# A change to a kernel

A Trainium2 kernel in raw Bass for eight cores. Each change is traced through the code before it is run; then its result is given, and at the end why.

## The inputs

From the reference program:

~~~python
D_MODEL = 1024
BATCH = 8
SEQ = 2048
DEPTH = 4
DEC_BATCH = 128
DEC_SEQ = 4
PAST_LEN = 16384
PAGE_SIZE = 128
W_A = D_MODEL
N_BLK_A = 8
BLK_A = W_A // N_BLK_A
W_B = D_MODEL
CONV_A = 4
CONV_B = 3
LRU_C = 8.0
ALPHA = (2.0 * DEPTH) ** 0.25
BETA = (8.0 * DEPTH) ** -0.25
LN_EPS = 1e-6
N_IN = 2 * W_A + 4 * W_B + 2 * D_MODEL
SPLITS = (W_A, 2 * W_A, 2 * W_A + W_B, 2 * W_A + 2 * W_B, 2 * W_A + 3 * W_B,
          2 * W_A + 4 * W_B, 2 * W_A + 4 * W_B + D_MODEL)
kernel_name = "hybrid_rglru_shortconv_adaln_deepnorm_step"
def setup_inputs(seed: int = 0) -> dict:
    key = jax.random.key(seed)
    ks = jax.random.split(key, 24)
    nrm = jax.random.normal
    f32 = jnp.float32
    a0 = jax.random.uniform(ks[12], (DEPTH, W_A), f32, 0.9, 0.999)
    return {
        "x_prompt": nrm(ks[0], (BATCH, SEQ, D_MODEL), f32),
        "x_sample": nrm(ks[1], (DEC_BATCH, DEC_SEQ, D_MODEL), f32),
        "state_rglru_h": 0.5 * nrm(ks[2], (DEPTH, DEC_BATCH, W_A), f32),
        "state_rglru_conv": nrm(ks[3], (DEPTH, DEC_BATCH, CONV_A - 1, W_A), f32),
        "state_sconv": 0.5 * nrm(ks[4], (DEPTH, DEC_BATCH, CONV_B - 1, W_B), f32),
        "c_prompt": nrm(ks[5], (BATCH, D_MODEL), f32),
        "c_sample": nrm(ks[6], (DEC_BATCH, D_MODEL), f32),
        "w_c": 0.5 * D_MODEL ** -0.5 * nrm(ks[7], (DEPTH, D_MODEL, 3 * D_MODEL), f32),
        "b_c": 0.01 * nrm(ks[8], (DEPTH, 3 * D_MODEL), f32),
        "w_in": D_MODEL ** -0.5 * nrm(ks[9], (DEPTH, D_MODEL, N_IN), f32),
        "conv_a_w": CONV_A ** -0.5 * nrm(ks[10], (DEPTH, CONV_A, W_A), f32),
        "conv_a_b": 0.01 * nrm(ks[11], (DEPTH, W_A), f32),
        "w_r": BLK_A ** -0.5 * nrm(ks[13], (DEPTH, N_BLK_A, BLK_A, BLK_A), f32),
        "b_r": 0.01 * nrm(ks[14], (DEPTH, W_A), f32),
        "w_i": BLK_A ** -0.5 * nrm(ks[15], (DEPTH, N_BLK_A, BLK_A, BLK_A), f32),
        "b_i": 0.01 * nrm(ks[16], (DEPTH, W_A), f32),
        "lru_lambda": jnp.log(a0) - jnp.log1p(-a0),
        "conv_b_w": CONV_B ** -0.5 * nrm(ks[17], (DEPTH, CONV_B, W_B), f32),
        "w_a_out": BETA * W_A ** -0.5 * nrm(ks[18], (DEPTH, W_A, D_MODEL), f32),
        "w_b_out": BETA * W_B ** -0.5 * nrm(ks[19], (DEPTH, W_B, D_MODEL), f32),
        "w_o": BETA * D_MODEL ** -0.5 * nrm(ks[20], (DEPTH, D_MODEL, D_MODEL), f32),
        "ln_g": 1.0 + 0.05 * nrm(ks[21], (DEPTH, D_MODEL), f32),
        "ln_b": 0.01 * nrm(ks[22], (DEPTH, D_MODEL), f32),
    }
~~~

## The kernel

This version passes the check below. Parts that the changes do not touch are left out, as marked.

~~~python
import contextlib
import numpy as np
import concourse.bass as bass
import concourse.mybir as mybir
from concourse.bass_utils import run_bass_kernel_spmd
F32 = mybir.dt.float32
BF16 = mybir.dt.bfloat16
AF = mybir.ActivationFunctionType
ALU = mybir.AluOpType
D = 1024
NCH = 8
DEPTH = 4
NCORES = 8
SEQ = 2048
NSB = 16
ST = 4
ALPHA = (2.0 * DEPTH) ** 0.25
LN_EPS = 1e-6
UNITS_PER_LAYER = 45
TW = 1088
NWB = 6
DMA_US = 3.3
class Buf:
    __slots__ = ("name", "w", "rs", "const", "solo")
    def __init__(self, name, solo=False):
        self.name = name
        self.solo = solo
        self.w = None
        self.rs = []
        self.const = False
class Op:
    __slots__ = ("eng", "fn", "deps", "sem", "val", "inc", "cost", "lat", "tbl", "idx", "start", "finish", "dma", "lock", "xfer")
ENGS = ("pe", "act", "dve", "pool", "sp")
SYNC_LAT = 0.08
TBL_SWITCH = 1.3
WINDOW = 100
PRIO_Q = 0.4
HOLD = 8
class Prog:
    def __init__(self, nc, stack):
        self.nc = nc
        self.stack = stack
        self.q = {e: [] for e in ENGS}
        self.esem = {e: stack.enter_context(nc.semaphore("sem_" + e)) for e in ENGS}
        self.dsem = {}
        self.dcnt = {}
        self.finals = []
        self.nops = 0
    def add(self, eng, fn, reads=(), writes=(), dma=None, cost=0.3, lat=0.0, tbl=0, lock=False, xfer=0.0):
        deps = []
        for b in reads:
            if b.w is not None:
                deps.append(b.w)
            if b.solo:
                deps.extend(r for r in b.rs if r.eng != eng)
        for b in writes:
            if b.w is not None:
                deps.append(b.w)
            deps.extend(b.rs)
        op = Op()
        op.eng = eng
        op.fn = fn
        op.cost = cost
        op.lat = lat
        op.tbl = tbl
        op.idx = self.nops
        self.nops += 1
        op.dma = dma
        op.lock = lock
        op.xfer = xfer
        op.start = None
        op.finish = None
        if dma is None:
            op.sem = self.esem[eng]
            op.val = None
            op.inc = 1
        else:
            if dma not in self.dsem:
                self.dsem[dma] = self.stack.enter_context(self.nc.semaphore("dsem_" + dma))
                self.dcnt[dma] = 0
            self.dcnt[dma] += 16
            op.sem = self.dsem[dma]
            op.val = self.dcnt[dma]
            op.inc = 16
        seen = set()
        dl = []
        for d in deps:
            if id(d) not in seen and d is not op:
                seen.add(id(d))
                dl.append(d)
        op.deps = dl
        for b in reads:
            if not b.const:
                b.rs.append(op)
        for b in writes:
            b.w = op
            b.rs = []
        self.q[eng].append(op)
        return op
# ... lines 100 to 209 left out
            def _(e):
                run("pe", e)
            @block.scalar
            def _(e):
                run("act", e)
            @block.vector
            def _(e):
                run("dve", e)
            @block.gpsimd
            def _(e):
                run("pool", e)
            @block.sync
            def _(e):
                run("sp", e)
def bc_last(ap, n):
    return bass.AP(ap.tensor, ap.offset, [list(x) for x in ap.ap] + [[0, n]])
def build_program():
    nc = bass.Bass("TRN2", target_bir_lowering=False, dynamic_dma_scratch_size=8192)
    with contextlib.ExitStack() as stack:
        _build(nc, stack)
    return nc
def _build(nc, stack):
    P = Prog(nc, stack)
    def dram(name, shape, kind):
        return nc.dram_tensor(name, shape, F32, kind=kind).ap()
# ... lines 235 to 246 left out
    def sb(name, shape, dt=F32):
        return stack.enter_context(nc.sbuf_tensor(name, shape, dt))
    def grid(name):
        return [[Buf(f"{name}{c}_{n}") for n in range(3)] for c in range(NCH)]
    X = sb("X", [128, NCH, TW])
    HN = sb("HN", [128, NCH, SEQ + 64], BF16)
    YA = sb("YA", [128, NCH, TW], BF16)
    YB = sb("YB", [128, NCH, TW], BF16)
    MG = sb("MG", [128, NCH, 576], BF16)
    XB, YAB, YBB, MGB = grid("X"), grid("YA"), grid("YB"), grid("MG")
    HNB = [[Buf(f"HN{c}_{n}") for n in range(5)] for c in range(NCH)]
    WB = [sb(f"WB{i}", [128, 2048], BF16) for i in range(NWB)]
    WBB = [Buf(f"WB{i}") for i in range(NWB)]
    WG = sb("WG", [128, 2048], BF16)
    WGB = Buf("WG")
    PRM = sb("PRM", [128, NCH, 64])
    PRMB = Buf("PRM")
    SST = sb("SST", [128, NCH, 96])
    SSTB = [Buf(f"SST{c}") for c in range(NCH)]
    PST = sb("PST", [128, DEPTH, NCH, 6])
    PSTB = [[Buf(f"PST{l}_{c}") for c in range(NCH)] for l in range(DEPTH)]
    MOD = sb("MOD", [128, 2, 24, 17])
    MODB = [[Buf(f"MOD{l}_{u}") for u in range(12)] for l in range(2)]
    SCTb = sb("SCTb", [128, NCH, 17], BF16)
    SCTB = Buf("SCT")
    SH = sb("SH", [128, DEPTH, NCH])
    S1 = sb("S1", [128, DEPTH, NCH])
    HBR = sb("HBR", [128, DEPTH, NCH])
    HBI = sb("HBI", [128, DEPTH, NCH])
    DERB = Buf("DER")
    IDN = sb("IDN", [128, 128])
    IDNB = Buf("IDN")
    ONES = sb("ONES", [128, 128])
    ONESB = Buf("ONES")
    class Ring:
        def __init__(self, name, n, w, dt=F32):
            t = sb(name, [128, n * w], dt)
            self.t = t
            self.ap = [t[:, i * w:(i + 1) * w] for i in range(n)]
            self.b = [Buf(f"{name}{i}") for i in range(n)]
            self.n = n
            self.k = 0
        def next(self):
            i = self.k
            self.k = (i + 1) % self.n
            return self.ap[i], self.b[i]
    RP = {}
    for nm, n in (("AX", 2), ("TZ", 2), ("BX", 2), ("TBZ", 2), ("XA", 2), ("TR", 2), ("TI", 2), ("A", 2), ("CB", 1),
                  ("TAB", 3)):
        wide = 516 if nm in ("AX", "CB") else 512
        narrow = {"AX": 112, "CB": 96, "TAB": 128}.get(nm, 64)
        RP[nm, "p"] = Ring("P" + nm, n, wide)
        RP[nm, "s"] = Ring("S" + nm, 1 if nm == "TAB" else n, narrow)
    RP["XAb", "p"] = Ring("PXAb", 2, 512, BF16)
    RP["XAb", "s"] = Ring("SXAb", 2, 64, BF16)
    RP["R", "p"] = Ring("PR", 1, 512)
    RP["R", "s"] = Ring("SR", 1, 64)
    RP["G", "s"] = Ring("SG", 2, 64)
    LT = sb("LT", [128, 4 * 512])
    LTA = [LT[:, i * 512:(i + 1) * 512] for i in range(4)]
    LTB = [Buf(f"LT{i}") for i in range(4)]
    lt = {"k": 0, "io": 0}
    def next_lt():
        k = lt["k"]
        lt["k"] = (k + 1) % 4
        return LTA[k], LTB[k]
    def next_io():
        k = lt["io"]
        lt["io"] = 1 - k
        return k, LT[:, k * 1024:(k + 1) * 1024], LTB[2 * k:2 * k + 2]
    STA = sb("STA", [128, 4, 12])
    MV = sb("MV", [128, 4, 2])
    RS = sb("RS", [128, 4, 2])
    STB = [Buf(f"ST{i}") for i in range(2)]
    LNR = sb("LNR", [128, 2, 512])
    LNRB = [Buf(f"LNR{i}") for i in range(2)]
    SQF = sb("SQF", [128, 2, 512])
    SQFB = [Buf(f"SQF{i}") for i in range(2)]
    F32R = mybir.dt.float32r
    AXX = mybir.AxisListType.X
    PS = [stack.enter_context(nc.psum_tensor(f"PS{i}", [128, 1024], F32)) for i in range(4)]
    BANKB = [Buf(f"BANK{i}", True) for i in range(8)]
    psn = {p.name for p in PS}
    def bank(i):
        return PS[i // 2][:, (i % 2) * 512:(i % 2) * 512 + 512]
    state = {"n": 0}
    used = [0, 1, 2, 3]
    held = [0, 0, 0, 0]
    def next_pair(hold=0):
        state["n"] += 1
        n = state["n"]
        k = min((i for i in range(4) if held[i] <= n), key=lambda i: used[i])
        used[k] = n + 4
        held[k] = n + hold
        return k
    def parts(t):
        r = [(t % 2, (t % 2) * 512, 512, "p")]
        if t == 1:
            r.append((2, 1024, 64, "s"))
        return r
    def home(t, kind):
        return (t, t * 512) if kind == "p" else (4, SEQ)
    def spread(base, extra):
        out = []
        for i, x in enumerate(base):
            out += x
            out += extra.get(i, [])
        return out
    NST = 4 * DEPTH
    cast = {}
    for l in range(1, DEPTH):
# ... lines 358 to 362 left out
        for u, w in zip(us, where):
            cast.setdefault(w, []).append(("W", u))
    def step(ex, j, *atoms):
        ex[j] = ex.get(j, []) + list(atoms)
    plan = [("IN",), ("H", 0, 0), ("H", 0, 1)]
    plan += [("M", 0, u) for u in (0, 4, 1, 5, 2, 6, 3, 7)]
    plan += [("HE", 0, 0), ("HE", 0, 1), ("RX",)]
    for s in range(NST + 1):
        a, la = s % 4, s // 4
        b, lb = (s - 1) % 4, (s - 1) // 4
        y, ly = (s - 2) % 4, (s - 2) // 4
        ex = {}
# ... lines 375 to 378 left out
        if s == 0:
            step(ex, 4, ("XS",), ("LN0",))
            pass
        if s == 1:
            for i in range(4):
                step(ex, i + 1, ("M", 0, 8 + i))
        l = la + 1
        if l < DEPTH:
            eight = [("M", l, u) for u in (0, 4, 1, 5, 2, 6, 3, 7)]
# ... lines 388 to 393 left out
            for i, m in enumerate(per.get(a, [])):
                step(ex, i * 5 // 8 if s == 2 else 2 * i + 1, m)
        if s >= 2:
            if ly < DEPTH - 1:
                step(ex, -1, ("LA", y, ly))
                step(ex, 5 if s == 2 else 3, ("LB", y, ly))
            elif y < 2:
                step(ex, -1, ("LN", y, ly))
                step(ex, 5, ("Y", y))
            elif s == NST:
                step(ex, 0, ("E", 2, 0))
                step(ex, 2, ("E", 2, 1))
        if s > 2 and lb == 0:
            step(ex, 6, ("X", b))
        elif s > 2:
            for c in range(NCH):
                step(ex, c, ("XL", b, c))
        if a == 0 and la < DEPTH:
            step(ex, 6, ("SL", la))
        if a == 2:
            step(ex, 6, ("SO", la))
        if a == 0 and s > 0:
            step(ex, 4, ("PO", la - 1))
        if a == 0 and la < DEPTH:
            plan += [("G", a, la)]
        plan += ex.get(-1, [])
        for j in range(NCH):
            if s < NST:
                plan += [("A", a, la, j)]
            if s > 0:
                plan += [("BA", b, lb, j), ("BB", b, lb, j)]
            plan += cast.get((s, j), [])
            plan += ex.get(j, [])
        if s > 0:
            plan += [("P3", b, lb, jj) for jj in range(4)]
    plan += [("E", 3, 0), ("E", 3, 1)]
    xsc_d = nc.dram_tensor("xsc", [4, 128, NCH * 512], F32, kind="Internal").ap()
    XSCB = [[Buf(f"XSC{i}_{c}") for c in range(NCH)] for i in range(4)]
    scr_d = nc.dram_tensor("scr", [DEPTH * UNITS_PER_LAYER, 128, 2048], BF16, kind="Internal").ap()
    SCRB = [Buf(f"SCR{i}") for i in range(DEPTH * UNITS_PER_LAYER)]
    def units_of(at):
        k = at[0]
        if k == "M":
            return [(None, at[1] * 12 + at[2])]
        if k == "A":
            return [(at[1], at[2] * UNITS_PER_LAYER + 1 + 3 * at[3] + i) for i in range(3)]
        if k in ("BA", "BB"):
            return [(at[1], at[2] * UNITS_PER_LAYER + 25 + 2 * at[3] + (k == "BB"))]
        if k == "P3":
            return [(at[1], at[2] * UNITS_PER_LAYER + 41 + at[3])]
        return []
    def load_unit(dst, dstB, key, t, u, reads=()):
        plain = t is not None and (t > 0 or u >= UNITS_PER_LAYER) and u % UNITS_PER_LAYER > 0
        if not plain:
            srcd = wc_d[u] if t is None else wmain_d[u]
            P.add("pool", lambda e: e.dma_start(out=dst[:, :], in_=srcd), reads=reads, writes=[dstB],
                  dma=f"wb{key}", cost=0.6, lat=2.2, xfer=DMA_US)
            if t == 0 and u % UNITS_PER_LAYER > 0:
                P.add("sp", lambda e: e.dma_start(out=scr_d[u], in_=dst[:, :]), reads=[dstB], writes=[SCRB[u]],
                      dma=f"ws{key}", cost=0.4, lat=2.2, xfer=1.56)
        else:
            P.add("sp", lambda e: e.dma_start(out=dst[:, :], in_=scr_d[u]), reads=[SCRB[u]], writes=[dstB],
                  dma=f"wh{key}", cost=0.4, lat=2.2, xfer=1.56)
    casts = []
    def cast_unit(u, after):
        k = len(casts)
        rd = [after] + ([SCRB[casts[k - 8]]] if k >= 8 else [])
        P.add("pool", lambda e: e.dma_start(out=scr_d[u], in_=wmain_d[u]), reads=rd, writes=[SCRB[u]],
              dma=f"pc{k % 8}", cost=0.6, lat=2.2, xfer=DMA_US)
        casts.append(u)
    lastx = {}
    def put_x(t, c):
        n, c0 = t % 2, (t % 2) * 512
        P.add("sp", lambda e: e.dma_start(out=xsc_d[t][:, c * 512:(c + 1) * 512], in_=X[:, c, c0:c0 + 512]),
              reads=[XB[c][n]] + ([XSCB[lastx[c]][c]] if c in lastx else []), writes=[XSCB[t][c]], dma=f"xp{c}",
              cost=0.2, lat=2.2, xfer=0.8)
        lastx[c] = t
    def get_x(t, c):
        n, c0 = t % 2, (t % 2) * 512
        P.add("sp", lambda e: e.dma_start(out=X[:, c, c0:c0 + 512], in_=xsc_d[t][:, c * 512:(c + 1) * 512]),
              reads=[XSCB[t][c]], writes=[XB[c][n]], dma=f"xg{c}", cost=0.2, lat=4.0, xfer=0.8)
    seq = [u for at in plan for u in units_of(at)]
    ws = {"load": 0, "get": 0, "free": 0}
    def ws_pump():
        while ws["load"] < len(seq) and ws["load"] < ws["free"] + NWB:
            j = ws["load"]
            slot = j % NWB
            load_unit(WB[slot], WBB[slot], slot, *seq[j])
            ws["load"] += 1
    def ws_get():
        ws_pump()
        i = ws["get"]
        assert i < ws["load"]
        ws["get"] += 1
        return WB[i % NWB], WBB[i % NWB]
    def ws_release(n=1):
        ws["free"] += n
        ws_pump()
    def fs(ap):
        return ap.free_size()
    def in_ps(ap):
        return ap.tensor.name in psn
    TBL = {AF.Tanh: 1, AF.Exp: 1, AF.Sqrt: 2, AF.Ln: 3}
    def act(out, in_, func, reads, writes, bias=None, scale=None):
        kw = {}
        nap = 0
        if bias is not None:
            kw["bias"] = bias
            nap += 0 if isinstance(bias, float) else 1
        if scale is not None:
            kw["scale"] = scale
            nap += 0 if isinstance(scale, float) else 1
        cost = (0.05 if in_ps(in_) else 0.093) + 0.093 * nap + fs(out) * 0.000833
        return P.add("act", lambda e: e.activation(out=out, in_=in_, func=func, **kw), reads, writes,
                     cost=cost, lat=0.17, tbl=TBL.get(func, 0))
    def ew(eng, fn, out, ins, reads, writes, ptr=False, rate=0.00104):
        n = fs(out)
        sbuf_ins = sum(1 for a in ins if not in_ps(a))
        if eng == "pool":
            cost, lock = 0.1 + n * (0.00217 if len(ins) > 1 else 0.0009), True
        else:
            fast = len(ins) == 1 and sbuf_ins == 1 and rate < 0.001
            cost = 0.068 + n * rate + (0.06 if ptr else 0.0)
            lock = (len(ins) > 1 and sbuf_ins > 1) or fast
        return P.add(eng, fn, reads, writes, cost=cost, lat=0.16, lock=lock)
    def tt(eng, out, in0, in1, op, reads, writes):
        return ew(eng, lambda e: e.tensor_tensor(out=out, in0=in0, in1=in1, op=op), out, [in0, in1], reads, writes)
    def ts(eng, out, in0, s1, op0, reads, writes):
        return ew(eng, lambda e: e.tensor_scalar(out=out, in0=in0, scalar1=s1, scalar2=None, op0=op0), out, [in0],
                  reads, writes, rate=0.00052)
    def stt(out, in0, scalar, in1, op0, op1, reads, writes):
        return ew("dve", lambda e: e.scalar_tensor_tensor(out=out, in0=in0, scalar=scalar, in1=in1, op0=op0, op1=op1),
                  out, [in0, in1], reads, writes, ptr=not isinstance(scalar, float))
    def cp(eng, out, in_, reads, writes):
        if eng == "act":
            return act(out, in_, AF.Copy, reads, writes)
        return ew(eng, lambda e: e.tensor_copy(out=out, in_=in_), out, [in_], reads, writes,
                  rate=0.00104 if in_ps(in_) else 0.00052)
    def mm_group(out, pairs, reads, writes, per=None):
        def fn(e):
            ins = None
            n = len(pairs)
            for i, (l_, r_) in enumerate(pairs):
                ins = e.matmul(out, l_, r_, start=(i == 0), stop=(i == n - 1))
            return ins
        if per is None:
            per = max(0.0285, 0.0025 + fs(out) / 2400.0)
        return P.add("pe", fn, reads, writes, cost=per * len(pairs), lat=0.25)
    def transpose(out, in_, ident, reads, writes):
        return P.add("pe", lambda e: e.transpose(out, in_, ident), reads, writes, cost=0.16, lat=0.25)
    def v4(ap):
        return ap.rearrange("p (c b t) -> p c b t", b=NSB, t=ST)
    def bc_mid(ap, k):
        a = [list(x) for x in ap.ap]
        return bass.AP(ap.tensor, ap.offset, [a[0], [0, k]] + a[1:])
    def v3(ap, inner):
        return ap.rearrange("p (b t) -> p b t", t=inner)
    def rows_T(src_ap, nrows, eng="sp", lat=2.2):
        k, io, iob = next_io()
        P.add(eng, lambda e: e.dma_start(out=io[:nrows, :], in_=src_ap), writes=iob, dma=f"io{k}{eng}", cost=0.1, lat=lat,
              xfer=1.6)
        pr = next_pair()
# ... lines 556 to 560 left out
    def evict_T(pst, bb, nrows, dst, dstb):
        for h in range(2):
            view = pst[:, h * 512:(h + 1) * 512].rearrange("p (c r) -> p c r", r=128)[:, :, 0:nrows]
            cp("act" if h else "dve", dst(4 * h), view, [bb[h]], dstb(4 * h))
    def load_rows(src, r, o, n):
        pst, bb = rows_T(src, r, lat=8.0)
        evict_T(pst, bb, r, lambda c: X[:, c:c + 4, o:o + r], lambda c: [XB[cc][n] for cc in range(c, c + 4)])
    def load_x(t):
        for tb in range(4):
            r0 = t * 512 + tb * 128
            load_rows(xp_d[r0:r0 + 128, :], 128, (t % 2) * 512 + tb * 128, t % 2)
    def load_xs():
        load_rows(xs_d[:, :], 64, 1024, 2)
    def flat(sl):
        return sl.rearrange("p a b -> p (a b)")
    def stats(srcs, h, i, srcB):
        k = 2 * h + i
        for q in range(2):
            P.add("dve", lambda e, q=q: e.bn_stats(out=STA[:, k, 6 * q:6 * q + 6], in_=srcs[q]), [srcB[q]], [STB[h]],
                  cost=0.6, lat=0.16)
        P.add("dve", lambda e: e.bn_aggr(out=MV[:, k, :], in_=STA[:, k, :]), [STB[h]], [STB[h]], cost=0.12, lat=0.16)
    def rstd(h, eps):
        k = 2 * h
        act(RS[:, k:k + 2, 0:1], MV[:, k:k + 2, 1:2], AF.Sqrt, [STB[h]], [STB[h]], bias=float(eps))
        P.add("dve", lambda e: e.reciprocal(out=RS[:, k:k + 2, 0:1], in_=RS[:, k:k + 2, 0:1]), [STB[h]], [STB[h]],
              cost=0.12, lat=0.16)
        stt(RS[:, k:k + 2, 1:2], MV[:, k:k + 2, 0:1], -1.0, RS[:, k:k + 2, 0:1], ALU.mult, ALU.mult, [STB[h]],
            [STB[h]])
    hs = {}
    raw = []
    def raw_x(t, tb, sl, sB):
        pr = next_pair()
        bb = [BANKB[2 * pr], BANKB[2 * pr + 1]]
        for c in range(NCH):
            transpose(PS[pr][:, c * 128:(c + 1) * 128], sl[:, c // 4, (c % 4) * 128:(c % 4) * 128 + 128], IDN[:, :],
                      reads=[sB[c // 4], IDNB], writes=[bb[c // 4]])
        o = t * 512 + tb * 128
        evict_T(PS[pr], bb, 128, lambda c: X[:, c:c + 4, o:o + 128], lambda c: [XB[cc][t] for cc in range(c, c + 4)])
# ... lines 599 to 629 left out
    def entry_evict(t, h, two):
        for q in range(2):
# ... lines 632 to 640 left out
            for cc in range(4):
# ... lines 642 to 645 left out
                src = bank(bk)[:, o:o + 256]
                rd = [BANKB[bk], modb(0, c), modb(0, 8 + c)]
                if cc < 2:
                    act(hn, src, AF.Identity, rd, [HNB[c][t]], bias=MOD[:, 0, c, 0:1], scale=MOD[:, 0, 8 + c, 0:1])
                else:
                    ew("dve", lambda e, hn=hn, src=src, c=c: e.tensor_scalar(
                        out=hn, in0=src, scalar1=MOD[:, 0, 8 + c, 0:1], scalar2=MOD[:, 0, c, 0:1], op0=ALU.mult,
                        op1=ALU.add), hn, [src], rd, [HNB[c][t]], ptr=True)
    ex = {"k": 0}
    exslots = []
    def leave(t, h):
        n, c0 = t % 2, (t % 2) * 512
        l = DEPTH - 1
        if not exslots:
            gt, bt = RP["TZ", "p"], RP["BX", "p"]
            for k, (r, row) in enumerate(((gt, 11), (bt, 12))):
                rowap = prm_d[l * 16 + row:l * 16 + row + 1, :]
                src = bass.AP(rowap.tensor, rowap.offset, [[0, 128], [1, D]])
                P.add("sp", lambda e, r=r, src=src: e.dma_start(out=r.t[:, :], in_=src), writes=r.b, dma=f"gb{k}",
                      cost=0.5, lat=2.2, xfer=1.6)
            for nm in ("XA", "TR", "TI", "A"):
                exslots.append(RP[nm, "p"])
        gt, bt = RP["TZ", "p"], RP["BX", "p"]
        prs = []
        for i in range(2):
            tb = 2 * h + i
            pr = next_pair()
            prs.append(pr)
            for c in range(NCH):
                transpose(PS[pr][:, c * 128:(c + 1) * 128], X[:, c, c0 + tb * 128:c0 + tb * 128 + 128], IDN[:, :],
                          reads=[XB[c][n], IDNB], writes=[BANKB[2 * pr + c // 4]])
            stats([bank(2 * pr + q) for q in range(2)], h, i, [BANKB[2 * pr], BANKB[2 * pr + 1]])
        rstd(h, LN_EPS / (ALPHA * ALPHA))
        for i in range(2):
            tb = 2 * h + i
            pr = prs[i]
            k = ex["k"]
            ex["k"] = (k + 1) % 4
            r = exslots[k]
            o = r.t[:, :]
            act(o, PS[pr][:, :], AF.Identity, [BANKB[2 * pr], BANKB[2 * pr + 1], STB[h]], r.b,
                bias=RS[:, tb, 1:2], scale=RS[:, tb, 0:1])
            tt("dve", o, o, gt.t[:, :], ALU.mult, r.b + gt.b, r.b)
            tt("pool", o, o, bt.t[:, :], ALU.add, r.b + bt.b, r.b)
            r0 = t * 512 + tb * 128
            op = P.add("sp", lambda e, o=o, r0=r0: e.dma_start(out=yp_d[r0:r0 + 128, :], in_=o), reads=r.b,
                       dma=f"ex{k}", cost=0.5, lat=2.2, xfer=1.6)
            P.finals.append(op)
    def load_sst(l):
        pst, bb = rows_T(sst_d[l], 96)
        evict_T(pst, bb, 96, lambda c: SST[:, c:c + 4, :], lambda c: SSTB[c:c + 4])
    def store_rows(nr, src_fn, srcbufs, dst_ap):
        pr = next_pair()
        pst = PS[pr]
        bb = [BANKB[2 * pr], BANKB[2 * pr + 1]]
        for c in range(NCH):
            transpose(pst[:nr, c * 128:(c + 1) * 128], src_fn(c), IDN[:, :], reads=[srcbufs[c], IDNB],
                      writes=[bb[c // 4]])
        k, io, iob = next_io()
        for h in range(2):
            cp("act" if h else "dve", io[:nr, h * 512:(h + 1) * 512], pst[:nr, h * 512:(h + 1) * 512], [bb[h]], [iob[h]])
        op = P.add("sp", lambda e: e.dma_start(out=dst_ap, in_=io[:nr, :]), reads=iob, dma=f"so{k}", cost=0.1, lat=2.2,
                   xfer=1.6)
        P.finals.append(op)
    def store_x(t):
        for (n, c0, W, kind) in parts(t):
            xb = [XB[c][n] for c in range(NCH)]
            if kind == "p":
                for tb in range(4):
# ... lines 715 to 719 left out
    def inputs():
        P.add("sp", lambda e: e.dma_start(out=IDN[:, :], in_=ident_d), writes=[IDNB], dma="misc", cost=0.1, lat=2.2)
        P.add("pool", lambda e: e.memset(ONES[:, :], 1.0 / D), writes=[ONESB])
        P.add("act", lambda e: e.activation(out=ONES[:, :].bitcast(F32R), in_=ONES[:, :], func=AF.Copy),
              [ONESB], [ONESB])
        P.add("pool", lambda e: e.memset(PST[:, :, :, :], 0.0),
              writes=[PSTB[l][c] for l in range(DEPTH) for c in range(NCH)])
        k, io, iob = next_io()
        P.add("sp", lambda e: e.dma_start(out=io[:17, :], in_=cvec_d), writes=iob, dma="cv", cost=0.1, lat=2.2)
        pst, bb = rows_T(prm_d, 64)
        sc_ = SQF[:17, :, :].rearrange("p a b -> p (a b)")
        act(sc_, io[:17, :], AF.Tanh, iob, SQFB, scale=0.5)
        stt(io[:17, :], sc_, 1.0, io[:17, :], ALU.add, ALU.mult, iob + SQFB, iob)
        evict_T(pst, bb, 64, lambda c: PRM[:, c:c + 4, :], lambda c: [PRMB])
        pr_ = next_pair()
        pb_ = [BANKB[2 * pr_]]
        for c in range(NCH):
            transpose(PS[pr_][:, c * 17:(c + 1) * 17], io[:17, c * 128:(c + 1) * 128], IDN[:17, :17],
                      reads=iob + [IDNB], writes=pb_)
        ts("dve", SCTb[:, :, :], PS[pr_][:, 0:136].rearrange("p (c r) -> p c r", r=17), 0.5, ALU.mult, pb_, [SCTB])
        for l in range(DEPTH):
            def prm_col(i):
                return PRM[:, :, l * 16 + i]
            act(S1[:, l, :], prm_col(7), AF.Exp, [PRMB], [DERB], scale=-1.0)
        for l in range(DEPTH):
            act(S1[:, l, :], S1[:, l, :], AF.Ln, [DERB], [DERB], bias=1.0)
        for l in range(DEPTH):
            ts("dve", SH[:, l, :], S1[:, l, :], -4.0, ALU.mult, [DERB], [DERB])
            ts("dve", S1[:, l, :], S1[:, l, :], -8.0, ALU.mult, [DERB], [DERB])
            ts("dve", HBR[:, l, :], PRM[:, :, l * 16 + 5], 0.5, ALU.mult, [PRMB], [DERB])
            ts("dve", HBI[:, l, :], PRM[:, :, l * 16 + 6], 0.5, ALU.mult, [PRMB], [DERB])
            ts("dve", PRM[:, :, l * 16 + 15], PRM[:, :, l * 16 + 15], 0.25 / ALPHA, ALU.mult, [PRMB], [PRMB])
        for b in [PRMB, DERB, IDNB, ONESB, SCTB]:
            b.const = True
    def mod_unit(l, u):
        wb, wbB = ws_get()
        pr = next_pair()
        pb = [BANKB[2 * pr]]
        j0 = 2 * u
        part, cc0 = j0 // 8, j0 % 8
        for h in range(2):
            mm_group(PS[pr][:, h * 17:(h + 1) * 17],
                     [(wb[:, kc * 256 + h * 128:kc * 256 + (h + 1) * 128], SCTb[:, kc, :]) for kc in range(NCH)],
                     reads=[SCTB, wbB], writes=pb)
        ws_release(1)
        acc = PS[pr][:, 0:34].rearrange("p (c r) -> p c r", r=17)
        bias = bc_last(PRM[:, cc0:cc0 + 2, l * 16 + 13 + part], 17)
        dst = MOD[:, l % 2, j0:j0 + 2, :]
        if part == 0:
            tt("dve", dst, acc, bias, ALU.add, pb + [PRMB], [MODB[l % 2][u]])
        elif part == 1:
            stt(dst, acc, 1.0, bias, ALU.add, ALU.add, pb + [PRMB], [MODB[l % 2][u]])
        else:
            stt(dst, acc, 0.25 / ALPHA, bias, ALU.mult, ALU.add, pb + [PRMB], [MODB[l % 2][u]])
    def modb(l, j):
        return MODB[l % 2][j // 2]
    def ln_stats(n, c0, W, kind, eps):
        pr = next_pair(HOLD)
        b1, b2 = 2 * pr, 2 * pr + 1
        ps1 = bank(b1)[:, 0:W]
        ps2 = bank(b2)[:, 0:W]
        ones = ONES[:, :].bitcast(F32R)
        acc, accB = next_lt()
        for c in range(NCH):
            xs_ = X[:, c, c0:c0 + W]
            if c == 1:
                tt("dve", acc, X[:, 0, c0:c0 + W], xs_, ALU.add, [XB[0][n], XB[1][n]], [accB])
            elif c > 1 and c < NCH - 1:
                tt("dve", acc, acc, xs_, ALU.add, [accB, XB[c][n]], [accB])
            k = c % 2
            act(SQF[:, k, :], xs_, AF.Square, [XB[c][n]], [SQFB[k]])
            if k == 1:
                r = (c // 2) % 2
                sq = LNR[:, r, :].bitcast(F32R)
                tt("dve", sq, SQF[:, 0, :], SQF[:, 1, :], ALU.add, SQFB, [LNRB[r]])
                P.add("pe", lambda e, c=c, sq=sq: e.matmul(ps2, ones, sq, start=(c == 1), stop=(c == NCH - 1)),
                      reads=[LNRB[r], ONESB], writes=[BANKB[b2]], cost=0.23, lat=0.25)
        xr = LNR[:, 0, :].bitcast(F32R)
        tt("dve", xr, acc, X[:, NCH - 1, c0:c0 + W], ALU.add, [accB, XB[NCH - 1][n]], [LNRB[0]])
        P.add("pe", lambda e: e.matmul(ps1, ones, xr, start=True, stop=True),
              reads=[LNRB[0], ONESB], writes=[BANKB[b1]], cost=0.23, lat=0.25)
        MM, MMB = RP["G", "s"].next() if kind == "s" else next_lt()
        MM = MM[:, 0:W]
        R, RB = RP["R", kind].next()
# ... lines 804 to 807 left out
        for c in range(NCH):
            xs_ = X[:, c, c0:c0 + W]
            tt("dve", xs_, xs_, ps1, ALU.subtract, [XB[c][n], BANKB[b1]], [XB[c][n]])
        return R, RB
    def ln_s(eps):
        pr = next_pair(1)
        b1, b2 = 2 * pr, 2 * pr + 1
        ps1, ps2 = bank(b1)[:, 0:64], bank(b2)[:, 0:64]
        ones = ONES[:, :].bitcast(F32R)
        xb = [XB[c][2] for c in range(NCH)]
        xs_ = X[:, :, 1024:1088]
        sq = SQF[:, 0, :].rearrange("p (c w) -> p c w", w=64)
        act(sq, xs_, AF.Square, xb, [SQFB[0]])
        for v_, vB, ps, b, k in ((xs_, xb, ps1, b1, 0), (sq, [SQFB[0]], ps2, b2, 1)):
            m1_, m_ = SQF[:, 1, k * 64:k * 64 + 64], LNR[:, k, 0:64].bitcast(F32R)
            P.add("dve", lambda e, m1_=m1_, v_=v_: e.reduce_sum(out=m1_, in_=v_.rearrange("p c w -> p w c"), axis=AXX),
                  vB, [SQFB[1]], cost=0.6, lat=0.16)
            cp("dve", m_, m1_, [SQFB[1]], [LNRB[k]])
            P.add("pe", lambda e, m_=m_, ps=ps: e.matmul(ps, ones, m_, start=True, stop=True), reads=[LNRB[k], ONESB],
                  writes=[BANKB[b]], cost=0.11, lat=0.25)
        MM, MMB = RP["G", "s"].next()
        R, RB = RP["R", "s"].next()
        act(MM, ps1, AF.Square, [BANKB[b1]], [MMB])
        tt("dve", R, ps2, MM, ALU.subtract, [BANKB[b2], MMB], [RB])
        act(R, R, AF.Ln, [RB], [RB], bias=float(eps), scale=1.0)
        act(R, R, AF.Exp, [RB], [RB], scale=-0.5)
        tt("dve", xs_, xs_, bc_mid(ps1, NCH), ALU.subtract, xb + [BANKB[b1]], xb)
        return R, RB, xs_, xb
    def ln_in_s(l):
        R, RB, xs_, xb = ln_s(LN_EPS)
        t, tB = next_lt()
        t3 = t.rearrange("p (c w) -> p c w", w=64)
        tt("dve", t3, xs_, bc_mid(R, NCH), ALU.mult, xb + [RB], [tB])
        tt("dve", v4(t), v4(t), bc_last(MOD[:, l % 2, 8:16, 1:17], ST), ALU.mult,
           [tB] + [modb(l, 8 + c) for c in range(NCH)], [tB])
        hn = HN[:, :, SEQ:SEQ + 64].rearrange("p c (b t) -> p c b t", t=ST)
        tt("dve", hn, v4(t), bc_last(MOD[:, l % 2, 0:8, 1:17], ST), ALU.add,
           [tB] + [modb(l, c) for c in range(NCH)], [HNB[c][4] for c in range(NCH)])
    def ln_out_s(l):
        R, RB, xs_, xb = ln_s(LN_EPS / (ALPHA * ALPHA))
        tt("dve", xs_, xs_, bc_mid(R, NCH), ALU.mult, xb + [RB], xb)
        tt("dve", xs_, xs_, bc_last(PRM[:, :, l * 16 + 11], 64), ALU.mult, xb + [PRMB], xb)
        tt("dve", xs_, xs_, bc_last(PRM[:, :, l * 16 + 12], 64), ALU.add, xb + [PRMB], xb)
    def ln_in(l, t, n, c0, W):
        R, RB = ln_stats(n, c0, W, "p", LN_EPS)
        for c in range(NCH):
            q, qB = next_lt()
            xs_ = X[:, c, c0:c0 + W]
            tt("pool" if c % 2 == 0 else "dve", q, xs_, R, ALU.mult, [XB[c][n], RB], [qB])
            act(HN[:, c, t * 512:t * 512 + 512], q, AF.Identity, [qB, modb(l, c), modb(l, 8 + c)], [HNB[c][t]],
                bias=MOD[:, l % 2, c, 0:1], scale=MOD[:, l % 2, 8 + c, 0:1])
    def ln_out(l, n, c0, W, kind):
        R, RB = ln_stats(n, c0, W, kind, LN_EPS / (ALPHA * ALPHA))
        for c in range(NCH):
            xs_ = X[:, c, c0:c0 + W]
            tt("pool" if (c % 2 == 0 and kind == "p") else "dve", xs_, xs_, R, ALU.mult, [XB[c][n], RB], [XB[c][n]])
            act(xs_, xs_, AF.Identity, [XB[c][n], PRMB], [XB[c][n]],
                bias=PRM[:, c, l * 16 + 12:l * 16 + 13], scale=PRM[:, c, l * 16 + 11:l * 16 + 12])
    def wcol(wb, kc, o):
        return wb[:, kc * 256 + o * 128:kc * 256 + (o + 1) * 128]
    def proj2(wb, wbB, one, two, W):
        pr = next_pair()
        ids = (2 * pr, 2 * pr + 1)
        for o in range(2):
            s_, sB, n, c0 = two if o else one
            mm_group(bank(ids[o])[:, 0:W], [(wcol(wb, kc, o), s_[:, kc, c0:c0 + W]) for kc in range(NCH)],
                     reads=[wbB] + [sB[kc][n] for kc in range(NCH)], writes=[BANKB[ids[o]]])
        return [(bank(i)[:, 0:W], BANKB[i]) for i in ids]
    def p1_stage1(l, c, t, n, c0, W, kind, wA, w1, w2):
        hn, h0_ = home(t, kind)
        hh = (HN, HNB, hn, h0_)
        def sc(idx):
            return PRM[:, c, l * 16 + idx:l * 16 + idx + 1]
        AX, AXB = RP["AX", kind].next()
        TZ, TZB = RP["TZ", kind].next()
        BX, BXB = RP["BX", kind].next()
        TBZ, TBZB = RP["TBZ", kind].next()
        XA, XAB = RP["XA", kind].next()
        TR, TRB = RP["TR", kind].next()
        TI, TIB = RP["TI", kind].next()
        A, AB = RP["A", kind].next()
        CB, CBB = RP["CB", kind].next()
        XAb, XAbB = RP["XAb", kind].next()
        S, SB_ = SST, SSTB[c]
# ... lines 892 to 943 left out
        pr = next_pair()
# ... lines 945 to 954 left out
    def p1_stage2(cx):
        l, c, n, c0, W, kind, (TZ, TZB), (XA, XAB), (TR, TRB), (TI, TIB), (A, AB) = cx
        act(XA, XA, AF.Sqrt, [XAB], [XAB], bias=0.25, scale=-0.25)
# ... lines 958 to 963 left out
        else:
            S, SB_ = SST, SSTB[c]
# ... lines 966 to 979 left out
        for (n, c0, W, kind) in parts(t):
# ... lines 981 to 988 left out
    def mgo(kind):
        return (0, 0) if kind == "p" else (512, 2)
    sq = {}
    def atom_b(t, l, j, second):
        wb, wbB = ws_get()
        y, yB = (YB, YBB) if second else (YA, YAB)
        n, c0, W, kind = parts(t)[0]
        hn, h0_ = home(t, "p")
        (o, oB), (g, gB) = proj2(wb, wbB, (y, yB, n, c0), (HN, HNB, hn, h0_), W)
        T, TB = RP["TAB", kind].next()
        act(T, g, AF.Tanh, [gB], [TB], scale=0.5)
        stt(T, T, 1.0, o, ALU.add, ALU.mult, [TB, oB], [TB])
        if second:
            M, MB = m1.pop(kind)
            m0, ms = mgo(kind)
            tt("dve", MG[:, j, m0:m0 + W], M, T, ALU.add, [MB, TB], [MGB[j][ms]])
        else:
            m1[kind] = (T, TB)
        if t == 1:
            if not second:
                sq["b"] = next_pair(3)
            pr = sq["b"]
            i = int(second)
            for o in range(2):
                s_, sB, k, k0 = (y, yB, 2, 1024) if o == 0 else (HN, HNB, 4, SEQ)
                mm_group(bank(2 * pr + o)[:, i * 64:i * 64 + 64],
                         [(wcol(wb, kc, o), s_[:, kc, k0:k0 + 64]) for kc in range(NCH)],
                         reads=[wbB] + [sB[kc][k] for kc in range(NCH)], writes=[BANKB[2 * pr + o]])
            if second:
                o, g = bank(2 * pr)[:, 0:128], bank(2 * pr + 1)[:, 0:128]
                T, TB = RP["TAB", "s"].next()
                act(T, g, AF.Tanh, [BANKB[2 * pr + 1]], [TB], scale=0.5)
                stt(T, T, 1.0, o, ALU.add, ALU.mult, [TB, BANKB[2 * pr]], [TB])
                tt("dve", MG[:, j, 512:576], T[:, 0:64], T[:, 64:128], ALU.add, [TB], [MGB[j][2]])
        ws_release(1)
    def atom_p3(t, l, jj):
        wo, woB = ws_get()
        n, c0, W, kind = parts(t)[0]
        pr = next_pair()
        for o in range(2):
            j = 2 * jj + o
            po = bank(2 * pr + o)[:, 0:W]
            pB = BANKB[2 * pr + o]
            mm_group(po, [(wcol(wo, kc, o), MG[:, kc, 0:W]) for kc in range(NCH)],
                     reads=[woB] + [MGB[kc][0] for kc in range(NCH)], writes=[pB])
            xs_ = X[:, j, c0:c0 + W]
            stt(xs_, po, MOD[:, l % 2, 16 + j, 0:1], xs_, ALU.mult, ALU.add,
                [pB, modb(l, 16 + j), XB[j][n]], [XB[j][n]])
        if t == 1:
            if jj == 0:
                sq["o"] = next_pair(5)
            pr = sq["o"]
            pB = BANKB[2 * pr]
            for o in range(2):
                mm_group(bank(2 * pr)[:, (2 * jj + o) * 64:(2 * jj + o) * 64 + 64],
                         [(wcol(wo, kc, o), MG[:, kc, 512:576]) for kc in range(NCH)],
                         reads=[woB] + [MGB[kc][2] for kc in range(NCH)], writes=[pB])
            if jj == 3:
                tq, tqB = next_lt()
                xb = [XB[c][2] for c in range(NCH)]
                xs_ = X[:, :, 1024:1088]
                tt("dve", v4(tq), v4(bank(2 * pr)), bc_last(MOD[:, l % 2, 16:24, 1:17], ST), ALU.mult,
                   [pB] + [modb(l, 16 + j) for j in range(NCH)], [tqB])
                tt("dve", xs_, xs_, tq.rearrange("p (c w) -> p c w", w=64), ALU.add, [tqB] + xb, xb)
        ws_release(1)
    def gate_weights(t, l):
        load_unit(WG, WGB, "g", 0, l * UNITS_PER_LAYER)
    lastw = [IDNB]
    for at in plan:
        k = at[0]
        if k == "IN":
            inputs()
        elif k == "W":
            cast_unit(at[1], lastw[0])
        elif k == "XL":
            get_x(at[1], at[2])
        elif k == "X":
            load_x(at[1])
        elif k == "Y":
            store_x(at[1])
        elif k == "M":
            mod_unit(at[1], at[2])
        elif k == "G":
            gate_weights(at[1], at[2])
        elif k == "A":
            atom_a(at[1], at[2], at[3])
            lastw[0] = YBB[at[3]][at[1] % 2]
        elif k == "BA":
            atom_b(at[1], at[2], at[3], False)
        elif k == "BB":
            atom_b(at[1], at[2], at[3], True)
        elif k == "P3":
            atom_p3(at[1], at[2], at[3])
        elif k == "LN0":
            ln_in_s(0)
        elif k == "RX":
            for tb, sl, sB in raw:
                raw_x(0, tb, sl, sB)
        elif k == "XS":
            load_xs()
        elif k == "H":
            entry(at[1], at[2])
        elif k == "HE":
            entry_evict(at[1], at[2], hs[at[1], at[2]])
        elif k == "E":
            leave(at[1], at[2])
        elif k in ("LN", "LA", "LB"):
            for (n, c0, W, kind) in parts(at[1]):
                if kind == "s":
                    if k != "LB":
                        ln_out_s(at[2])
                    if k != "LA" and at[2] < DEPTH - 1:
                        ln_in_s(at[2] + 1)
                    continue
                if k != "LB":
                    ln_out(at[2], n, c0, W, kind)
                if k != "LA" and at[2] < DEPTH - 1:
                    ln_in(at[2] + 1, at[1], n, c0, W)
                    for c_ in range(NCH):
                        put_x(at[1], c_)
        elif k == "SL":
            load_sst(at[1])
        elif k == "SO":
            l_ = at[1]
            store_rows(96, lambda c: SST[:, c, :], SSTB, sso_d[l_])
        elif k == "PO":
            l_ = at[1]
            store_rows(6, lambda c: PST[:, l_, c, :], PSTB[l_], pst_d[l_])
# ... lines 1117 to 1119 left out
def _unit(W, cols):
    sub = W[:, cols]
    return np.ascontiguousarray(sub.reshape(8, 128, 256).transpose(1, 0, 2).reshape(128, 2048))
def _pack_weights(w_c, w_in, w_r, w_i, w_a_out, w_b_out, w_o):
    wmain = np.empty((DEPTH * UNITS_PER_LAYER, 128, 2048), np.float32)
    wc = np.empty((DEPTH * 12, 128, 2048), np.float32)
    ar = np.arange(128)
    for l in range(DEPTH):
        base = l * UNITS_PER_LAYER
        g = np.empty((128, 8, 256), np.float32)
        for c in range(8):
# ... lines 1131 to 1134 left out
        for c in range(8):
            cc = c * 128 + ar
            wmain[k] = _unit(w_in[l], np.concatenate([0 * 1024 + cc, 1 * 1024 + cc])); k += 1
            wmain[k] = _unit(w_in[l], np.concatenate([2 * 1024 + cc, 4 * 1024 + cc])); k += 1
# ... lines 1139 to 1153 left out
_NC_CACHE = {}
def kernel(x_prompt, x_sample, state_rglru_h, state_rglru_conv, state_sconv, c_prompt, c_sample,
# ... lines 1156 to 1196 left out
    R = res.results
# ... lines 1198 to 1208 left out
~~~

## The check

Each version is built for the chip and then run in the instruction-level simulator with its race detector on. The run must end, and the outputs must be finite and agree with the reference within bounds. A version can fail by a data race, a semaphore race, a deadlock, NaN or inf, wrong values, a read of memory that it has not written, or a refusal by the build. The simulator fills memory that was never written with NaN and refuses most reads of bytes that still belong to an earlier tile.

## Change 1, to the kernel above

~~~diff
--- before.py
+++ after.py
@@ -406,12 +406,14 @@
         if s > 2 and lb == 0:
             step(ex, 6, ("X", b))
         elif s > 2:
-            for c in range(NCH):
+            for c in range(0, NCH, 2):
                 step(ex, c, ("XL", b, c))
         if a == 0 and la < DEPTH:
             step(ex, 6, ("SL", la))
         if a == 2:
             step(ex, 6, ("SO", la))
+        if s > 0 and s % 4 == 1 and la < DEPTH - 1:
+            step(ex, 0, ("DR", la + 1))
         if a == 0 and s > 0:
             step(ex, 4, ("PO", la - 1))
         if a == 0 and la < DEPTH:
@@ -447,7 +449,7 @@
         if not plain:
             srcd = wc_d[u] if t is None else wmain_d[u]
             P.add("pool", lambda e: e.dma_start(out=dst[:, :], in_=srcd), reads=reads, writes=[dstB],
-                  dma=f"wb{key}", cost=0.6, lat=2.2, xfer=DMA_US)
+                  dma=f"wb{key}", cost=0.6, lat=4.5, xfer=DMA_US)
             if t == 0 and u % UNITS_PER_LAYER > 0:
                 P.add("sp", lambda e: e.dma_start(out=scr_d[u], in_=dst[:, :]), reads=[dstB], writes=[SCRB[u]],
                       dma=f"ws{key}", cost=0.4, lat=2.2, xfer=1.56)
@@ -464,14 +466,18 @@
     lastx = {}
     def put_x(t, c):
         n, c0 = t % 2, (t % 2) * 512
-        P.add("sp", lambda e: e.dma_start(out=xsc_d[t][:, c * 512:(c + 1) * 512], in_=X[:, c, c0:c0 + 512]),
-              reads=[XB[c][n]] + ([XSCB[lastx[c]][c]] if c in lastx else []), writes=[XSCB[t][c]], dma=f"xp{c}",
-              cost=0.2, lat=2.2, xfer=0.8)
+        cc = (c, c + 1)
+        P.add("pool", lambda e: e.dma_start(out=xsc_d[t][:, c * 512:c * 512 + 1024].rearrange("p (c w) -> p c w", w=512),
+                                            in_=X[:, c:c + 2, c0:c0 + 512]),
+              reads=[XB[k][n] for k in cc] + ([XSCB[lastx[c]][c]] if c in lastx else []), writes=[XSCB[t][k] for k in cc],
+              dma=f"xp{c}", cost=0.6, lat=3.0, xfer=1.6)
         lastx[c] = t
     def get_x(t, c):
         n, c0 = t % 2, (t % 2) * 512
-        P.add("sp", lambda e: e.dma_start(out=X[:, c, c0:c0 + 512], in_=xsc_d[t][:, c * 512:(c + 1) * 512]),
-              reads=[XSCB[t][c]], writes=[XB[c][n]], dma=f"xg{c}", cost=0.2, lat=4.0, xfer=0.8)
+        cc = (c, c + 1)
+        P.add("pool", lambda e: e.dma_start(out=X[:, c:c + 2, c0:c0 + 512],
+                                            in_=xsc_d[t][:, c * 512:c * 512 + 1024].rearrange("p (c w) -> p c w", w=512)),
+              reads=[XSCB[t][k] for k in cc], writes=[XB[k][n] for k in cc], dma=f"xg{c}", cost=0.6, lat=4.0, xfer=1.6)
     seq = [u for at in plan for u in units_of(at)]
     ws = {"load": 0, "get": 0, "free": 0}
     def ws_pump():
@@ -743,14 +749,15 @@
             act(S1[:, l, :], prm_col(7), AF.Exp, [PRMB], [DERB], scale=-1.0)
         for l in range(DEPTH):
             act(S1[:, l, :], S1[:, l, :], AF.Ln, [DERB], [DERB], bias=1.0)
-        for l in range(DEPTH):
-            ts("dve", SH[:, l, :], S1[:, l, :], -4.0, ALU.mult, [DERB], [DERB])
-            ts("dve", S1[:, l, :], S1[:, l, :], -8.0, ALU.mult, [DERB], [DERB])
-            ts("dve", HBR[:, l, :], PRM[:, :, l * 16 + 5], 0.5, ALU.mult, [PRMB], [DERB])
-            ts("dve", HBI[:, l, :], PRM[:, :, l * 16 + 6], 0.5, ALU.mult, [PRMB], [DERB])
-            ts("dve", PRM[:, :, l * 16 + 15], PRM[:, :, l * 16 + 15], 0.25 / ALPHA, ALU.mult, [PRMB], [PRMB])
+        derive(0)
         for b in [PRMB, DERB, IDNB, ONESB, SCTB]:
             b.const = True
+    def derive(l):
+        ts("dve", SH[:, l, :], S1[:, l, :], -4.0, ALU.mult, [DERB], [DERB])
+        ts("dve", S1[:, l, :], S1[:, l, :], -8.0, ALU.mult, [DERB], [DERB])
+        ts("dve", HBR[:, l, :], PRM[:, :, l * 16 + 5], 0.5, ALU.mult, [PRMB], [DERB])
+        ts("dve", HBI[:, l, :], PRM[:, :, l * 16 + 6], 0.5, ALU.mult, [PRMB], [DERB])
+        ts("dve", PRM[:, :, l * 16 + 15], PRM[:, :, l * 16 + 15], 0.25 / ALPHA, ALU.mult, [PRMB], [PRMB])
     def mod_unit(l, u):
         wb, wbB = ws_get()
         pr = next_pair()
@@ -1081,6 +1088,8 @@
             atom_p3(at[1], at[2], at[3])
         elif k == "LN0":
             ln_in_s(0)
+        elif k == "DR":
+            derive(at[1])
         elif k == "RX":
             for tb, sl, sB in raw:
                 raw_x(0, tb, sl, sB)
@@ -1104,7 +1113,7 @@
                     ln_out(at[2], n, c0, W, kind)
                 if k != "LA" and at[2] < DEPTH - 1:
                     ln_in(at[2] + 1, at[1], n, c0, W)
-                    for c_ in range(NCH):
+                    for c_ in range(0, NCH, 2):
                         put_x(at[1], c_)
         elif k == "SL":
             load_sst(at[1])
~~~

### Trace

1. The hunks in order:
   - Plan: `XL` is emitted for c = 0, 2, 4, 6. A new atom `("DR", la + 1)` goes in at j = 0 when s % 4 == 1.
   - `load_unit`: the scheduler estimate `lat` of the pool load goes from 2.2 to 4.5.
   - `put_x` and `get_x`: they move from sp to pool, and one DMA covers channels c and c+1. Semaphores are `xp{c}` and `xg{c}` for even c; buffers are `XB[c..c+1][n]` and `XSCB[t][c..c+1]`.
   - `inputs`: the loop over the layers becomes `derive(0)`. `derive(l)` is a new function that writes SH, S1, HBR, HBI and PRM column l*16+15.
   - Dispatch: `DR` calls `derive`, and the put loop steps by two.

2. When does `DR` run? `s > 0 and s % 4 == 1 and la < DEPTH - 1` holds at s = 1, 5, 9, with la = 0, 1, 2, so layers 1, 2, 3 are derived. At s = 13, la = 3 is excluded. Layer 0 comes from `derive(0)`. Each layer is derived once, so the in-place scalings (S1 by -8, column 15 by 0.25/ALPHA) are not doubled. Layer l's `A` atoms begin at s = 4l, three steps after its `DR` at s = 4l-3.

3. Inside `derive`: does SH read S1 before S1 is scaled? Both ops read and write `DERB`, so the S1 op depends on the SH op through `b.w`. S1[l] itself comes from the Exp and Ln activations, which remain in `inputs` for all four layers. They form a chain on DERB, and `derive(0)` takes the last Ln as its dependency. `derive(1)` depends on the HBI op of `derive(0)`, which is later in that chain. The values are there.

4. PRMB and DERB are marked `const` after `derive(0)`. From then on `if not b.const: b.rs.append(op)` records no reader, so a later `derive` write waits for no earlier reader. Are any bytes shared? SH[:, 1, :], S1[:, 1, :], HBR[:, 1, :] and HBI[:, 1, :] are separate from layer 0's entries, and layer 0's readers use layer 0's. The PRM write is column 31 for l = 1; the printed `A` and LN readers take l*16 + idx, with ln_out using 11 and 12. Column 15 of a layer is read only in `mod_unit` with part = 2, units 8 to 11. Readers later in the plan do wait, because the dependency on `b.w` is added regardless of `const`. The missing reader list costs nothing for those columns.

5. Could `mod_unit(l, 8..11)` come before `DR` of layer l? For l = 0 it is at s = 1, after `derive(0)`. For l >= 1 the placement `per` is left out (lines 388 to 393). Printed: the list `eight` holds units 0 to 7. Layer l's first consumer of units 8 to 11 is P3 at s = 4l+1. For the first round `i * 5 // 8 if s == 2` fits eight units into j = 0..4, before `("LB", y, ly)` at j = 5. Units 8 to 11 ahead of `DR` would need them at step a = 0, ahead of the units that `LB` needs sooner. No printed line shows that; it remains an unseen line.

6. The strided PRM write interleaves with concurrent reads of neighbouring columns. An overlap test by whole span would object. The passing code already has X[:, :, 1024:1088] written under XB[c][2] while X[:, c, 0:512] is used under XB[c][0], so interleaving distinct bytes is normal here. The distinct columns close this one.

7. `put_x` shapes, for c = 0: the DRAM slice 0:1024 viewed as p, 2, 512, against X[:, 0:2, c0:c0+512]. Both are [128, 2, 512] F32. For c = 6: slice 3072:4096 of 4096 columns and X[:, 6:8]. Dim 0 is the partition, and the later dims stay inside the row. There is no cast, no PSUM and no transpose, so the pool queue is legal.

8. Order on `xp0`: put(0) at s = 2 brings 16, put(1) at s = 3 brings 32. put(1) reads `XSCB[lastx[0]][0]`, whose writer is put(0), so the second is issued after the first completes. `lastx` is keyed by even c, as is every call. Writing both XSCB[t][k] gives both channels the same writer. At s = 6, put(0) of the next layer depends on get(0) as a reader of XSCB[0][0] and XSCB[0][1].

9. `get_x`: first trip s = 5, b = 0. get(0, 0) at j = 0 reads XSCB[0][0..1] and writes XB[0..1][0]. Channel 1 is now fetched one j earlier. Does something still need X[:, 1, 0:512]? The last user of n = 0 was tile 2, whose `LB` and puts were at s = 4, and the readers in `rs` include put(2). At s = 5 the LN work is on tile 3, n = 1. Middle trip s = 10, b = 1: n = 1, while the LN is on tile 0. Last trip s = 16, b = 3: get(3) writes n = 1 after `Y` of tile 1 at s = 15, while `E` handles tile 2 on n = 0. All c+1 channels are covered, and P3 reads XB[j][n] with the DMA as `w`.

10. Order on `xg0`: get(0) at s = 5 and get(1) at s = 6 write different n, and get(1) directly waits for put(3) and put(1), not get(0). Can both be in flight and mix increments? The Trainium skill on DMA warns that two DMAs sharing a semaphore can satisfy a wait early. The printed dependency set is the one sp had: the pairs do not drop any edge. Whether `run` or `emit` adds an ordering on a shared DMA semaphore is in left-out lines. This stays a residual risk, neither created by a printed edge nor closed by one.

11. Moving to pool brings a new neighbour: in `ln_in`, `tt("pool" if c % 2 == 0 ...)` reads X for even c, and a later pool get overwrites those bytes. `P.add` records the pool tt in `rs`, and `deps.extend(b.rs)` on the write includes same-engine ops. Issue order alone would not be enough, as the Trainium skill on GPSIMD says of work spread over the eight cores; the dependency on the op's semaphore covers it if `run` emits same-engine waits. `run` is left out, so this is not settled by print. For puts the last writer of X is the dve subtract in `ln_stats`, another engine.

12. Can pool block itself? A pool DMA now waits for DVE or ACT results of the LN, while those need pool tt results. The edges all point backwards in the plan, so an order that respects `deps` has no cycle. The changed `lat`, `cost` and `xfer` values feed only the scheduler and remove no dependency.

13. Weighing: no printed line gives a certain fault. The riskiest new access is the pool get over X that pool tt ops read; `deps.extend(b.rs)` closes it as far as the print goes. Next come the const-marked columns of `derive`, closed by disjoint layers and by `deps.append(b.w)` for readers. The forecast is a pass, with an ordering fault through the unseen emission as the main doubt.

Verdict before the run: it passes the check (chance of passing: 72 in 100).

### Result

The version failed with a semaphore race.

~~~text
SemaphoreRace: DVE (I-31379) waits for semaphore $149 dsem_xg2 >= 160, which can be met by Pool (I-35602) (incremented it to 160) and also by Pool (I-35822) (incremented it to 176): on hardware the wait may pass after either.
~~~

## Trying a fix

Step 10 found this fault. On `dsem_xg2`, 160 is the tenth get (tile 1) and 176 the eleventh (tile 2); the two write different `n`, so no edge orders them for DVE's wait. A semaphore per `c` and `n` puts each count behind the reuse of its `XB`, for every `xg` pair.

~~~diff
--- before.py
+++ after.py
@@ -478,5 +478,5 @@
         P.add("pool", lambda e: e.dma_start(out=X[:, c:c + 2, c0:c0 + 512],
                                             in_=xsc_d[t][:, c * 512:c * 512 + 1024].rearrange("p (c w) -> p c w", w=512)),
-              reads=[XSCB[t][k] for k in cc], writes=[XB[k][n] for k in cc], dma=f"xg{c}", cost=0.6, lat=4.0, xfer=1.6)
+              reads=[XSCB[t][k] for k in cc], writes=[XB[k][n] for k in cc], dma=f"xg{c}_{n}", cost=0.6, lat=4.0, xfer=1.6)
     seq = [u for at in plan for u in units_of(at)]
     ws = {"load": 0, "get": 0, "free": 0}
~~~

Successive gets on one semaphore now write the same `XB[c..c+1][n]`, so the later one waits for P3 and LN ops that waited for the earlier one. Four even channels times two halves make eight semaphores, as many `xg` names as before the change. No dependency or byte range moves. The remaining doubts are a second fault hidden so far, such as a `derive` order in left-out plan lines, and the unseen scheduler's use of the name. Chance of passing: 84 in 100.

The patched version passed the check.

The run confirms that a semaphore per `c` and `n` removes the reported race and that the outputs agree; the patched version was not run on a chip. The patch cures the fault: it adds no edge, keeps the paired Pool transfers and gives up no overlap that the printed code shows. The other transfer that the change moved to Pool needs no such mend, since `put_x` already chains its DMAs through `lastx`.

## Why change 1 failed

The message applies this rule: an increment that a wait did not count must be ordered after that wait, or after the increments that it counted. The passing kernel shared the name `xg{c}` too, but issued its gets on sp among weight loads that wait for freed slots; those waits likely ordered the gets, and the move to Pool left them behind. The lines that order and emit the queues are left out, so that part is inferred; the unordered pair itself is in the message. The Trainium skill on DMA adds that two in-flight DMAs on one semaphore can fill a count early, so a chip could read stale X.

The trace in hindsight. Step 10 reached the place and let it go. It noted that the two gets write different n, that get(1) does not wait for get(0), and cited the skill's warning. It then leaned on "the pairs do not drop any edge", as if an order were only an edge in `deps`. The queue is an order too: on sp, `get_x` stood among `wh` loads with `writes=[dstB]`, which wait for the matmuls that read the slot. On Pool at layer 3 the gate unit is the only main weight unit still loaded there, because `plain` sends the others to sp. Pool's `tt` ops in `ln_out` wait for DVE as well, but no printed edge keeps the eleventh get behind those of tile 1 at layer 3. Step 12 is right that the changed estimates remove no dependency, but they feed the scheduler, so they can move a get within its queue.

Step 8 had the contrast at hand: `put_x` serializes its increments through `lastx`. `get_x` has no such chain.

Step 13 then ranked the Pool overwrite and the const columns above this and did not name the shared semaphore. Its main doubt, "an ordering fault through the unseen emission", looked to left-out lines, while the shared name `xg{c}` was printed.

To carry over. When a DMA moves to another issuing queue, list the waits of its old neighbours, and check that successive DMAs on one semaphore are still ordered with each other or with the waits on it. Dependencies through different buffers order them only where they lead from the later DMA back to that wait or to the DMAs that it counted.
